# A change to a kernel

A Trainium2 kernel in raw Bass. Each change is traced through the code before it is run; then its result is given, and at the end why.

## The inputs

From the reference program:

~~~python
D_MODEL = 2048
BATCH = 1
SEQ = 256
DEPTH = 1
DEC_BATCH = 1
DEC_SEQ = 32
PAST_LEN = 128
CHUNK = 64
D_CONV = 1024
CONV_WIDTH = 31
N_HEADS = 16
N_KV_HEADS = 4
HEAD_DIM = 64
GROUP = N_HEADS // N_KV_HEADS
D_ATTN = N_HEADS * HEAD_DIM
KV_DIM = N_KV_HEADS * HEAD_DIM
D_MIX = D_CONV + D_ATTN
IN_COLS = 2 * D_CONV + D_ATTN + 2 * KV_DIM
ROT_DIM = HEAD_DIM // 4
ROPE_THETA = 500000.0
WINDOW = 128
WINDOW_CHUNKS = WINDOW // CHUNK
N_MEM = 256
MEM_HEADS = 4
MEM_HEAD_DIM = 128
D_MEM = MEM_HEADS * MEM_HEAD_DIM
PEER_HEADS = 8
N_KEYS = 128
N_EXPERTS = N_KEYS * N_KEYS
PEER_DK = 256
PEER_TOPK = 16
PEER_BLOCK = 256
EPS = 1e-6
NEG = -1e30
kernel_name = "hymba_conformer_swa_peer_stream_step"
~~~

The reference program's inputs, by name, type and shape:

~~~text
x_prompt: float32 [1, 256, 2048]
x_sample: float32 [1, 32, 2048]
mem_prompt: float32 [1, 256, 2048]
cache_conv: float32 [1, 1, 30, 1024]
cache_swa_k: float32 [1, 1, 128, 4, 64]
cache_swa_v: float32 [1, 1, 128, 4, 64]
cache_mem_k: float32 [1, 1, 256, 4, 128]
cache_mem_v: float32 [1, 1, 256, 4, 128]
norm_mix_g: float32 [1, 2048]
w_in: float32 [1, 2048, 3584]
conv_dw_w: float32 [1, 31, 1024]
conv_dw_b: float32 [1, 1024]
conv_ln_g: float32 [1, 1024]
conv_ln_b: float32 [1, 1024]
swa_sinks: float32 [1, 16]
w_out: float32 [1, 2048, 2048]
norm_cross_g: float32 [1, 2048]
norm_mem_g: float32 [1, 2048]
w_cq: float32 [1, 2048, 512]
w_ck: float32 [1, 2048, 512]
w_cv: float32 [1, 2048, 512]
w_co: float32 [1, 512, 2048]
norm_ffn_g: float32 [1, 2048]
peer_wq: float32 [1, 2048, 2048]
peer_subkeys: float32 [1, 8, 2, 128, 128]
peer_u: float32 [1, 16384, 2048]
peer_v: float32 [1, 16384, 2048]
norm_final_g: float32 [2048]
~~~

## The kernel

This version passes the check below. Parts that the changes do not touch are left out, as marked.

~~~python
from contextlib import ExitStack, contextmanager
import concourse.bass as bass
import numpy as np
from concourse import mybir
F32 = mybir.dt.float32
F32R = mybir.dt.float32r
U32 = mybir.dt.uint32
ALU = mybir.AluOpType
ACT = mybir.ActivationFunctionType
AX = mybir.AxisListType
ds = bass.ds
P = 128
D = 2048
DT = D // P
NP_, NS = 256, 32
N = NP_ + NS
MEM = 256
CONV = 1024
CT = CONV // P
TAPS = 31
HIST = TAPS - 1
XW = HIST + NP_ + HIST + NS
YW = XW - HIST
S0 = HIST + NP_
HD = 64
CHUNK = 64
WINDOW = 128
PAST = 128
MH = 4
K16 = 16
NKEYS = 128
EPS = 1e-6
LOWEST = -3.0e38
ROT = 16
THETA = 500000.0
GLU0, VKQ0, MEM0, OUT0, CQ0, CO0, PQ0, U0, V0 = 0, 16, 28, 36, 52, 56, 60, 76, 204
SLOTS = V0 + 128
RAW = 4
AHEAD = 2
MEM_K0, MEM_STEP = 0, 4
MEM_PARTS = 8 * DT // MEM_STEP
# ... lines 42 to 49 stand in the diff
XROW_IT, HST_IT, TURN_S = 29, 30, 1
XROW_EVAC, HST_EVAC = 4 * XROW_IT + TURN_S + 1, 4 * HST_IT + TURN_S + 1
CO_NEXT = {8: 2, 11: 3}
NA = 32
NU = NP_ - NA
UNITS, HEADS = 18, 8
GROUP = P // NA
GROUPS = HEADS // GROUP
PICKS_A = GROUPS * K16
SAMPLE_UNIT, SAMPLE_PAIR = 16, 8
PAIR_ORDER = (0, 1, 4, 2, 5, 3, 6, 7, 8)
PICKS = 32
DC = D // 512
PQ_PARTS = {3: (0, 0), 4: (0, 1), 5: (1, 0), 6: (1, 1), 8: (2, 0), 9: (2, 1), 10: (3, 0), 11: (3, 1), 14: (8, 0)}
PQ_TOP, PQ_EXP, PQ_GATES = {6: 0, 11: 1}, {7: 0, 12: 1}, {7: 0, 12: 1}
PQ_PACK = {9: 0, 14: 1}
PQ_SUMS = {12: 8, 13: 8}
PARTS = {4: (8, 1), 5: (9, 0), 7: (9, 1), 12: (4, 0), 15: (4, 1), 17: (5, 0), 20: (5, 1), 29: (10, 0), 32: (10, 1), 35: (11, 0),
         37: (11, 1), 44: (6, 0), 47: (6, 1), 49: (7, 0), 52: (7, 1), 63: (12, 0), 65: (12, 1), 68: (13, 0), 71: (13, 1),
         79: (14, 0), 81: (14, 1), 84: (15, 0), 87: (15, 1), 101: (16, 0), 105: (16, 1), 109: (17, 0), 113: (17, 1)}
TOP = {7: 4, 20: 2, 37: 5, 52: 3, 71: 6, 87: 7, 113: 8}
EXP = {n + 1: p for n, p in TOP.items()}
GATES = {n + 2: p for n, p in TOP.items()}
# ... lines 73 to 80 left out
A_CHUNK = 4
# ... lines 82 to 94 left out
Q_GMIX, Q_GCROSS, Q_GMEM, Q_GFFN, Q_GFIN, Q_CW, Q_CB, Q_LG, Q_LB, Q_SINK = 0, 16, 32, 48, 64, 80, 328, 336, 344, 352
Q_W = 364
# ... lines 97 to 102 left out
        self.eng, self.sem, self.n, self.it = eng, sem, 0, 0
    def done(self, ins, by=1):
        ins.then_inc(self.sem, by)
        self.n += by
    def wait(self, back=0):
# ... lines 108 to 115 left out
def swa_units():
    units = []
    for g in range(4):
        lo, t0 = HD * (g % 2), 4 * (g // 2)
        for c in range(4):
# ... lines 121 to 123 left out
            units.append(dict(kind="prompt", g=g, lo=lo, t0=t0, q0=c * CHUNK, nq=CHUNK, subs=2, rows=P,
                              keys=(k0, k1 - k0), nk=k1 - k0, pieces=pieces, sink=2 * g))
    for g in range(4):
        lo, t0 = HD * (g % 2), 4 * (g // 2)
        units.append(dict(kind="sample", g=g, lo=lo, t0=t0, q0=NP_, nq=NS, subs=1, rows=P, nk=WINDOW + NS,
                          pieces=[(0, P, 5), (P, NS, 4)], sink=8 + g))
    return units
def build(nc, dr):
    swa = swa_units()
    ctx = ExitStack()
    with ctx:
        def sb(where, name, shape, dt=F32):
            return where.enter_context(nc.sbuf_tensor(name, shape, dt))
        def sem(name):
            return ctx.enter_context(nc.semaphore(name))
        cst = sb(ctx, "cst", [P, C_W])
        par = sb(ctx, "par", [P, Q_W])
# ... lines 141 to 148 left out
        xh, xl = xhl[:, :, 0], xhl[:, :, 1]
# ... lines 150 to 161 left out
        sqsum = sb(ctx, "sqsum", [P, N])
# ... lines 163 to 168 left out
        with e:
            mkvT = sb(e, "mkvT", [P, 8, MEM])
            mvtok = sb(e, "mvtok", [P, 2, MH * P])
            with ExitStack() as o:
                sqb = sb(o, "sqb", [P, 2, 2, N])
# ... lines 174 to 177 left out
            smkT = sb(e, "smkT", [P, MH, MEM])
# ... lines 179 to 181 left out
            with ExitStack() as o:
# ... lines 183 to 185 left out
                glu = sb(o, "glu", [P, CT, XW])
                y = sb(o, "y", [P, CT, N])
# ... lines 188 to 266 left out
        sinks = par[:, Q_SINK:Q_SINK + 12]
        banks = [[tile[:, c, :] for c in range(DC)] for tile in (acc, mis)]
        spare = hT[:].rearrange("p a n -> p (a n)")
        part3, sres = spare[0:NS, 0:D], spare[0:NS, D:2 * D]
        ssq, sroot, srstd, stmp = sqt[:, 0:16], sqt[:, 16:20], sqt[:, 20:24], sqt[:, 24:28]
        def bcast(ap, n, axis):
            return ap.unsqueeze(axis).broadcast_to(list(ap.shape[:axis]) + [n] + list(ap.shape[axis:]))
        const_in, par_in = sem("const_in"), sem("par_in")
        mem_in = [sem(f"mem_in{n}") for n in range(4)]
        x_in = [sem(f"x_in{n}") for n in range(4)]
        xg_ready = sem("xg_ready")
        mem_sq, mem_ready, mem_stat = sem("mem_sq"), sem("mem_ready"), sem("mem_stat")
        raw_in = [sem(f"raw_in{n}") for n in range(RAW)]
        hi_done, lo_done, slot_used = sem("hi_done"), sem("lo_done"), sem("slot_used")
        acc_free = sem("acc_free")
        split_hi, split_lo = sem("split_hi"), sem("split_lo")
        sq_done, sq_used = sem("sq_done"), sem("sq_used")
        stat_done, root_done, rstd_done = sem("stat_done"), sem("root_done"), sem("rstd_done")
        pool_own, dve_own = sem("pool_own"), sem("dve_own")
        gate_done, sig_done, sgr_done = sem("gate_done"), sem("sig_done"), sem("sgr_done")
        hist_in, cache_in, conv_dve = sem("hist_in"), sem("cache_in"), sem("conv_dve")
        hist_zero, eps_ready, early_out, top_ready = sem("hist_zero"), sem("eps_ready"), sem("early_out"), sem("top_ready")
        vt_done, vt_out = sem("vt_done"), sem("vt_out")
# ... lines 290 to 295 stand in the diff
            return {n: sem(f"{tag}_{n}") for n in names}
        sw, cr = att_sems("swa"), att_sems("cross")
        co_done, co_free = sem("co_done"), sem("co_free")
        co_sq, co_sq_used = sem("co_sq"), sem("co_sq_used")
        smem_in, sk_in = sem("smem_in"), sem("sk_in")
        pq_score, pq_out = sem("pq_score"), sem("pq_out")
        eidx_ready, xs_ready, xrow_turned, xrow_out = sem("eidx_ready"), sem("xs_ready"), sem("xrow_turned"), sem("xrow_out")
        pick_in = [sem("pick_in0"), sem("pick_in1")]
        dot_done, sgelu_done, sact_ready, vsum_done = sem("dot_done"), sem("sgelu_done"), sem("sact_ready"), sem("vsum_done")
        hst_turned, hst_copied, hst_out, hst_in = sem("hst_turned"), sem("hst_copied"), sem("hst_out"), sem("hst_in")
        res_turned, part_in, part_sum = sem("res_turned"), sem("part_in"), sem("part_sum")
        routed, exp_done = sem("routed"), sem("exp_done")
        zeroed, zero_out, cells_ready = sem("zeroed"), sem("zero_out"), sem("cells_ready")
        xn_ready, xn_free, sums_ready = sem("xn_ready"), sem("xn_free"), sem("sums_ready")
        xs4_ready, own_ready, packed_in = sem("xs4_ready"), sem("own_ready"), sem("packed_in")
        pick_a_in = [sem("pick_a_in0"), sem("pick_a_in1"), sem("pick_a_in2")]
        dot_a_done, gelu_a_done, h_a_out = sem("dot_a_done"), sem("gelu_a_done"), sem("h_a_out")
        scattered = [sem("scattered0"), sem("scattered1")]
        half_out, gelu_done, h_out = sem("half_out"), sem("gelu_done"), sem("h_out")
        hg_in, prod_done, ah_done, act_ready = sem("hg_in"), sem("prod_done"), sem("ah_done"), sem("act_ready")
# ... lines 316 to 323 left out
        def swa_scores(k, un):
            lo, t0, g = un["lo"], un["t0"], un["g"]
            rows = slice(lo, lo + HD)
            if un["kind"] == "prompt":
                k0, nk = un["keys"]
                return [(mis[:, k % 2, 256 * j:256 * j + nk],
                         qch[rows, un["q0"] // CHUNK, t0 + 2 * j:t0 + 2 * j + 2, :].rearrange("p t q -> p (t q)"),
                         kvT[rows, 2 + g // 2, k0:k0 + nk]) for j in range(2)]
            q = qsm[rows, t0:t0 + 4, :].rearrange("p t q -> p (t q)")
# ... lines 333 to 338 left out
        def swa_result(un):
            rows, t = slice(un["lo"], un["lo"] + HD), 8 + un["t0"]
            src = mis[rows, 3, 0:4 * un["nq"]].rearrange("p (t q) -> p t q", t=4)
            at = (rows, slice(t, t + 4), slice(un["q0"], un["q0"] + un["nq"]))
            return xh[at], xl[at], src
# ... lines 344 to 347 left out
        SWA = dict(units=swa, sems=sw, scores=swa_scores, value=swa_value, result=swa_result, scale=HD ** -0.5)
        block = ctx.enter_context(nc.Block())
        @block.sync
        def _(sp):
            sp.dma_start(par[:], dr["par"]).then_inc(par_in, 16)
# ... lines 353 to 437 left out
        def _(act):
            def hi_next(base, i, s, stride=4):
                n = s + AHEAD
                act.wait_ge(raw_in[n % 4], 16 * (base // 4 + (stride // 4) * i + n // 4 + 1))
                act.activation(wh[:, n % 4], raw[:, n % 4], ACT.Copy).then_inc(hi_done, 1)
            def split(dst, src, gain):
                act.activation(dst, src, ACT.Copy, scale=gain).then_inc(split_hi, 1)
            def one(ap):
                return ap.rearrange("p a n -> p (a n)")
            def norm_root(n, src, which, count, cols=N):
# ... lines 448 to 450 left out
                act.activation(root[:, 0:cols], src[:, 0:cols], ACT.Sqrt, bias=eps[:, 0:1], scale=1.0 / D).then_inc(root_done, 1)
            act.wait_ge(par_in, 16)
            for t in range(DT):
                if t % 4 == 0:
                    act.wait_ge(x_in[t // 4], 16)
                if t == 4:
                    act.wait_ge(raw_in[0], 16)
                    act.activation(wh[:, 0], raw[:, 0], ACT.Copy).then_inc(hi_done, 1)
                split(xh[:, t, :], hT[:, t, :], par[:, Q_GMIX + t:Q_GMIX + t + 1])
            act.wait_ge(raw_in[1], 16)
            act.activation(wh[:, 1], raw[:, 1], ACT.Copy).then_inc(hi_done, 1)
            def glu_iteration(i, first=False, last=False):
                for s in range(4):
                    if not (last and s >= 4 - AHEAD):
                        hi_next(GLU0, i, s)
                    if last:
                        for t in range(4 * s, 4 * s + 4):
                            act.activation(xg[:, t, :], hT[:, t, :], ACT.Copy, scale=par[:, Q_GMIX + t:Q_GMIX + t + 1]).then_inc(xg_ready, 1)
# ... lines 469 to 480 left out
            for n in range(4):
                at = slice(4 * n, 4 * n + 4)
                act.wait_ge(mem_in[n], 16)
                act.activation(memsq[:, at, :], memT[:, at, :], ACT.Square).then_inc(mem_sq, 1)
                act.wait_ge(mem_sq, n + 1)
                for m in range(4 * n, 4 * n + 4):
                    ins = act.activation(memT[:, m, :], memT[:, m, :], ACT.Copy, scale=par[:, Q_GMEM + m:Q_GMEM + m + 1])
                ins.then_inc(mem_ready, 1)
            for n, (bank, ln, tiles) in enumerate(((0, P, (0, 2)), (1, P, (2, 3)), (2, CHUNK, (3, 4)), (3, NS, (4, 5)))):
                act.wait_ge(vt_done, 1 + n)
                nt = tiles[1] - tiles[0]
                act.activation(vtok[0:ln, tiles[0]:tiles[1], :],
                               mis[0:ln, bank, 0:256 * nt].rearrange("p (t c) -> p t c", t=nt), ACT.Copy).then_inc(vt_out, 1)
            def attention(A, hooks):
                S, units, n = A["sems"], A["units"], len(A["units"])
                for k in range(n + 4):
                    if k in hooks:
                        hooks[k]()
                    if 0 <= k - 3 < n:
                        un = units[k - 3]
                        act.wait_ge(S["turned"], k - 2)
                        if k >= 4:
                            act.wait_ge(S["value"], k - 3)
                        R = un["rows"]
                        for m, (a, ln, _) in enumerate(un["pieces"]):
                            last = act.activation(probT[0:ln, 2 * m:2 * m + un["subs"], 0:R],
                                                  mis[0:ln, 2, 256 * m:256 * m + P * un["subs"]].rearrange("p (j r) -> p j r", r=P)[:, :, 0:R], ACT.Copy)
                        last.then_inc(S["turnout"], 1)
                    if 0 <= k - 4 < n:
                        act.wait_ge(S["value"], k - 3)
                        dh, _, src = A["result"](units[k - 4])
                        act.activation(dh, src, ACT.Copy).then_inc(S["valhi"], 1)
                    if k < n:
                        un, r = units[k], k % 2
                        R = un["rows"]
                        act.wait_ge(S["negmax"], k + 1)
                        if k >= 3:
                            act.wait_ge(S["turned"], k - 2)
                        for j in range(un["subs"]):
                            last = act.activation(prob[0:R, k % 3, 256 * j:256 * j + un["nk"]], mis[0:R, r, 256 * j:256 * j + un["nk"]], ACT.Exp,
                                                  bias=small[0:R, r, 2 + j:3 + j], scale=A["scale"], accum_out=small[0:R, r, 6 + j:7 + j])
                        if A is SWA:
                            last = act.activation(small[:, r, 8:8 + un["subs"]], small[:, r, 4:4 + un["subs"]], ACT.Exp)
                        last.then_inc(S["prob"], 1)
            def ln_squares():
                act.wait_ge(ln_mean, 2)
                for c in range(4):
                    if c >= 2:
                        act.wait_ge(ln_used, c - 1)
                    act.activation(sqb[:, c % 2], y[:, 2 * c:2 * c + 2, :], ACT.Square).then_inc(ln_sq, 1)
# ... lines 531 to 551 stand in the diff
                               ACT.Copy).then_inc(vt_out, 1)
            act.wait_ge(split_lo, DT + CT)
            act.wait_ge(slot_used, OUT0)
            act.wait_ge(early_out, 16 * 7)
            with act.Fori(0, 4) as i:
                for s in range(4):
                    hi_next(OUT0, i, s)
                    act.wait_ge(acc_free, slot_no(OUT0, i, s) + 5)
                    split(one(bh[:, ds(4 * i + s, 1), :]), one(hT[:, ds(4 * i + s, 1), :]), par[:, ds(Q_GCROSS + 4 * i + s, 1)])
            def cross_exp(h):
                r = h % 2
                act.wait_ge(cr["negmax"], h + 1)
                if h >= 2:
                    act.wait_ge(cr["turned"], h - 1)
                for t, (rows, src) in enumerate(((P, mis[:, 0, 0:MEM]), (P, mis[:, 0, MEM:2 * MEM]), (NS, sample_bank(h)[0:NS, 0:MEM]))):
                    last = act.activation(cprob[0:rows, r, MEM * t:MEM * t + MEM], src, ACT.Exp, bias=small[0:rows, r, 3 + t:4 + t],
                                          scale=P ** -0.5, accum_out=small[0:rows, r, 6 + t:7 + t])
                last.then_inc(cr["prob"], 1)
            def cross_turnout(h):
# ... lines 571 to 573 left out
                act.activation(probT[:].rearrange("p a b -> p (a b)"), mis[:, 2, :], ACT.Copy)
                act.activation(probS[:].rearrange("p a b -> p (a b)"), sample_bank(h)[:, MEM:MEM + 2 * NS], ACT.Copy).then_inc(cr["turnout"], 1)
            def cross_hi(h):
                act.wait_ge(cr["value"], h + 1)
                act.activation(ch[:, h, :], mis[:, 3, 0:N], ACT.Copy).then_inc(cr["valhi"], 1)
# ... lines 579 to 597 left out
            for m in range(DT):
                act.wait_ge(co_free, m + 1)
                split(xh[:, m, :], hT[:, m, :], par[:, Q_GFFN + m:Q_GFFN + m + 1])
# ... lines 601 to 623 left out
            def normal_hi():
                for j in range(DT):
# ... lines 626 to 631 left out
                    split(xuh[:, j, :], xn[:, j, 0:NU], par[:, Q_GFFN + j:Q_GFFN + j + 1])
            def pq_scores(i, s):
# ... lines 634 to 636 left out
                act.activation(stok[:, h:2 * HEADS:HEADS, s % 2, :], mis[:, s % 2, 0:2 * P].rearrange("p (t c) -> p t c", t=2), ACT.Copy)
                act.activation(stok[rows, SAMPLE_UNIT + h // 4, s % 2, :], mis[rows, s % 2, 2 * P:3 * P], ACT.Copy).then_inc(pq_out, 1)
# ... lines 639 to 664 left out
            def half_evac(q):
# ... lines 666 to 669 left out
                act.activation(hsum[:, q % 2], acc[:, c:c + 2, NU:2 * NU], ACT.Copy).then_inc(half_out, 1)
            act.sem_inc(gelu_done, 1)
            def row_evac(to, c, count):
                if c == 0:
                    act.wait_ge(xrow_turned, count)
                act.activation(to[:, 512 * c:512 * c + 512], mis[:, c, :], ACT.Copy).then_inc(xrow_out, 1)
            def hst_evac(s):
                if s == 0:
                    act.wait_ge(hst_turned, 1)
                act.activation(hst[0:NS, 512 * s:512 * s + 512], mis[0:NS, s, :], ACT.Copy).then_inc(hst_copied, 1)
            def four_times(count):
                act.wait_ge(xs_ready, count)
                act.activation(xs4[:], bcast(xs[:], P // NS, 2), ACT.Copy).then_inc(xs4_ready, 1)
            def gelu_a(c):
                at = slice(A_CHUNK * c, A_CHUNK * c + A_CHUNK)
                act.wait_ge(dot_a_done, A_CHUNK * c + A_CHUNK)
                act.activation(hs_a[:, 1, at], hs_a[:, 0, at], ACT.Gelu).then_inc(gelu_a_done, 1)
# ... lines 687 to 712 left out
            def act_hi(b, r):
                act.wait_ge(prod_done, b + 1)
                act.activation(ah[:, r], gin[:], ACT.Copy).then_inc(ah_done, 1)
# ... lines 716 to 738 left out
            def final_root(n, rows):
                act.activation(sroot[0:rows, n:n + 1], ssq[0:rows, 12 + n:13 + n], ACT.Sqrt, bias=eps[0:rows, 0:1],
                               scale=1.0 / D).then_inc(fin_root, 1)
# ... lines 742 to 752 left out
        def _(dve):
            own = Own(dve, dve_own)
            def lo_next(base, i, s, stride=4):
                n = s + AHEAD
                dve.wait_ge(hi_done, slot_no(base, i, s, stride) + AHEAD + 1)
                dve.tensor_tensor(wl[:, n % 4], raw[:, n % 4], wh[:, n % 4].bitcast(F32), ALU.subtract).then_inc(lo_done, 1)
            def slot_ready(base, i, s, stride=4):
                dve.wait_ge(slot_used, slot_no(base, i, s, stride) + 1)
            def split(dst, src, gain, hi, count):
                dve.wait_ge(split_hi, count)
                dve.scalar_tensor_tensor(dst, src, gain, hi.bitcast(F32), ALU.mult, ALU.subtract).then_inc(split_lo, 1)
            def one(ap):
                return ap.rearrange("p a n -> p (a n)")
            def norm_recip(n, src, cols=N):
# ... lines 767 to 770 left out
                own.done(dve.tensor_scalar(t, src[:, 0:cols], 1.0 / D, EPS, ALU.mult, ALU.add))
# ... lines 772 to 775 left out
                own.done(dve.tensor_scalar(t, t, -0.5, 1.5, ALU.mult, ALU.add))
# ... lines 777 to 783 left out
            for t in range(DT):
                if t == 4:
                    dve.wait_ge(hi_done, 1)
                    dve.tensor_tensor(wl[:, 0], raw[:, 0], wh[:, 0].bitcast(F32), ALU.subtract).then_inc(lo_done, 1)
                split(xl[:, t, :], hT[:, t, :], par[:, Q_GMIX + t:Q_GMIX + t + 1], xh[:, t, :], t + 1)
            dve.wait_ge(hi_done, 2)
            dve.tensor_tensor(wl[:, 1], raw[:, 1], wh[:, 1].bitcast(F32), ALU.subtract).then_inc(lo_done, 1)
            def conv(ct, first, n0, n1):
                for n in range(n0, n1):
                    a = n % 2
                    if n == 31:
                        own.wait(0)
                        dve.tensor_tensor(one(y[:, ds(ct, 1), 0:NP_]), cacc[:, 0, 0:NP_], cacc[:, 1, 0:NP_], ALU.add)
                        dve.tensor_tensor(one(y[:, ds(ct, 1), NP_:N]), cacc[:, 0, S0:YW], cacc[:, 1, S0:YW], ALU.add).then_inc(conv_dve, 1)
                        continue
                    x = one(glu[:, ds(ct, 1), n:n + YW])
                    w = par[:, ds(Q_CW + TAPS * ct + n, 1)]
# ... lines 801 to 804 left out
                    if n == 0:
                        own.done(dve.tensor_scalar(cacc[:, 0, :], x, w, par[:, ds(Q_CB + ct, 1)], ALU.mult, ALU.add))
                    elif n == 1:
                        own.done(dve.tensor_scalar(cacc[:, 1, :], x, w, None, ALU.mult))
                    else:
                        own.done(dve.scalar_tensor_tensor(cacc[:, a, :], x, w, cacc[:, a, :], ALU.mult, ALU.add))
            def glu_iteration(i, with_conv, first=False, last=False):
                for s in range(4):
# ... lines 813 to 823 left out
                    else:
                        dve.wait_ge(sgr_done, 2 * i + s // 2 + 1)
                        ct = 2 * i + s // 2
                        dve.tensor_tensor(one(glu[:, ds(ct, 1), HIST:HIST + NP_]), acc[:, s, 0:NP_], gsb[:, 2, 0:NP_], ALU.mult)
                        dve.tensor_tensor(one(glu[:, ds(ct, 1), HIST + S0:XW]), acc[:, s, NP_:N], gsb[:, 2, NP_:N], ALU.mult).then_inc(acc_free, 1)
# ... lines 829 to 841 left out
            def vkq(n):
# ... lines 843 to 850 left out
                steps = 32 * (CT - CONV_VKQ)
                for m in range(steps * n // 12, steps * (n + 1) // 12):
                    conv(CONV_VKQ + m // 32, False, m % 32, m % 32 + 1)
            def q_parts(t, *others):
                yield [qch[:, :, ds(t, 1), :].rearrange("p c a q -> p (c a) q")] + [
                    o[:, 0:NP_].rearrange("p (c q) -> p c q", q=CHUNK) for o in others]
                yield [one(qsm[:, ds(t, 1), :])] + [o[:, NP_:N] for o in others]
            for n in range(12):
                vkq(n)
            def rope(n):
# ... lines 861 to 871 left out
                for x, other, sn, cs, tmp in parts:
                    ins = dve.tensor_tensor(x, x, tmp, ALU.add)
# ... lines 874 to 876 left out
            def attention(A, hooks):
                S, units, n = A["sems"], A["units"], len(A["units"])
                for k in range(n + 4):
                    if k in hooks:
                        hooks[k]()
                    if 0 <= k - 4 < n:
                        dve.wait_ge(S["valhi"], k - 3)
                        dh, dl, src = A["result"](units[k - 4])
                        dve.tensor_tensor(dl, src, dh.bitcast(F32), ALU.subtract).then_inc(S["vallo"], 1)
                    if k < n:
                        un, r = units[k], k % 2
                        R, m = un["rows"], un["subs"]
                        dve.wait_ge(S["score"], k + 1)
                        if k >= 2:
                            dve.wait_ge(S["prob"], k - 1)
                            dve.wait_ge(S["norm"], k - 1)
                        src = mis[0:R, r, :].rearrange("p (j c) -> p j c", j=2)[:, 0:m, 0:un["nk"]]
                        own.done(dve.tensor_reduce(small[0:R, r, 0:m], src, AX.X, ALU.max))
                        own.wait(0)
                        if A is SWA:
                            c = un["sink"]
                            own.done(dve.scalar_tensor_tensor(small[:, r, 2:2 + m], small[:, r, 0:m], -A["scale"], negsink[:, c:c + m], ALU.mult, ALU.min))
                            own.wait(0)
                            dve.tensor_tensor(small[:, r, 4:4 + m], small[:, r, 2:2 + m], sinks[:, c:c + m], ALU.add).then_inc(S["negmax"], 1)
                        else:
                            dve.tensor_scalar(small[0:R, r, 2:2 + m], small[0:R, r, 0:m], -A["scale"], None, ALU.mult).then_inc(S["negmax"], 1)
                    if 0 <= k - 1 < n:
                        un, r = units[k - 1], (k - 1) % 2
                        R, m = un["rows"], un["subs"]
                        dve.wait_ge(S["prob"], k)
                        tot = small[0:R, r, 6:6 + m]
                        if A is SWA:
                            own.done(dve.tensor_tensor(tot, tot, small[0:R, r, 8:8 + m], ALU.add))
                            own.wait(0)
                        own.done(dve.reciprocal(small[0:R, r, 10:10 + m], tot))
                        own.wait(0)
                        for j in range(m):
                            p = prob[0:R, (k - 1) % 3, 256 * j:256 * j + un["nk"]]
                            last = dve.tensor_scalar(p, p, small[0:R, r, 10 + j:11 + j], None, ALU.mult)
                        last.then_inc(S["norm"], 1)
            def ln_center():
                dve.wait_ge(ln_stat, 1)
                dve.tensor_scalar(sqt[:], acc[:, 0, 0:N], 1.0 / CONV, None, ALU.mult).then_inc(ln_mean, 1)
                dve.wait_ge(ln_mean, 1)
                dve.tensor_tensor(y[:], y[:], bcast(sqt[:], CT, 1), ALU.subtract).then_inc(ln_mean, 1)
            def ln_scale():
                dve.wait_ge(ln_root, 1)
                own.done(dve.reciprocal(sqsum[:], root[:]))
# ... lines 925 to 934 stand in the diff
                    rope(ROPE_EARLY + k)
                if k == MEM_K0 + 1:
                    norm_recip(1, acc[:, 1], MEM)
# ... lines 938 to 943 stand in the diff
                slot_ready(MEM0, 0, m)
                dve.tensor_tensor(mkvT[:, m, :], acc[:, 2 + m % 2, 0:MEM], rstd[:, 0, 0:MEM], ALU.mult).then_inc(acc_free, 1)
            def out_lo(n):
                lo_next(OUT0, 0, n - AHEAD)
            steps = {k: lambda k=k: early(k) for k in range(MEM_K0 + 21)}
            attention(SWA, {**steps, LN_K0 + 1: lambda: (ln_center(), early(LN_K0 + 1)), LN_K0 + 6: lambda: (ln_scale(), early(LN_K0 + 6)),
                            21: lambda: out_lo(0), 23: lambda: out_lo(1)})
            with dve.Fori(0, 4) as i:
                for s in range(4):
                    lo_next(OUT0, i, s)
                    slot_ready(OUT0, i, s)
                    t = one(hT[:, ds(4 * i + s, 1), :])
                    dve.tensor_tensor(t, t, acc[:, s, 0:N], ALU.add).then_inc(acc_free, 1)
                    dve.wait_ge(acc_free, slot_no(OUT0, i, s) + 5)
                    split(one(bl[:, ds(4 * i + s, 1), :]), t, par[:, ds(Q_GCROSS + 4 * i + s, 1)],
                          one(bh[:, ds(4 * i + s, 1), :]), DT + CT + 4 * i + s + 1)
            def cross_query(h):
                slot_ready(CQ0, 0, h)
                dve.tensor_tensor(qcT[:, h, :], acc[:, h, 0:N], rstd[:, 0, :], ALU.mult).then_inc(acc_free, 1)
# ... lines 963 to 980 left out
            def cross_lo(h):
                dve.wait_ge(cr["valhi"], h + 1)
                dve.tensor_tensor(cl[:, h, :], mis[:, 3, 0:N], ch[:, h, :].bitcast(F32), ALU.subtract).then_inc(cr["vallo"], 1)
            def co_sum(m):
# ... lines 985 to 988 left out
                dve.tensor_tensor(hT[:, m, :], hT[:, m, :], co_bank(m), ALU.add).then_inc(co_free, 1)
            def co_split(m):
                dve.wait_ge(co_free, m + 1)
                split(xl[:, m, :], hT[:, m, :], par[:, Q_GFFN + m:Q_GFFN + m + 1], xh[:, m, :], 2 * DT + CT + m + 1)
# ... lines 993 to 1041 left out
            def normal_lo():
                for j in range(DT):
                    split(xul[:, j, :], xn[:, j, 0:NU], par[:, Q_GFFN + j:Q_GFFN + j + 1], xuh[:, j, :], 3 * DT + CT + j + 1)
# ... lines 1045 to 1048 left out
            def route(un, part):
                S = [stok[:, un, j, :] for j in range(2)]
                if part == 0:
# ... lines 1052 to 1065 left out
                    own.done(dve.tensor_tensor(cand[:], bcast(v12[:, 0, :], K16, 2), bcast(v12[:, 1, :], K16, 1), ALU.add))
# ... lines 1067 to 1085 left out
                own.done(dve.tensor_reduce(gij[:, 1:3, un, :], eqb[:], AX.X, ALU.add))
            def u_evac(q):
# ... lines 1088 to 1092 left out
                dve.tensor_tensor(hbg[:, c:c + 2, :], acc[:, c:c + 2, 0:NU], hsum[:, q % 2], ALU.add).then_inc(acc_free, 2)
            def softmax_top(pair):
                two = slice(2 * pair, 2 * pair + 2)
                own.wait(0)
                dve.tensor_tensor(gij[:, 0, two, :], tv[:, two, :], bcast(tv[:, two, 0], K16, 2), ALU.subtract).then_inc(top_ready, 1)
            def softmax_gates(pair):
                gates = gij[:, 0, 2 * pair:2 * pair + 2, :]
                dve.wait_ge(exp_done, PAIR_ORDER.index(pair) + 1)
                own.done(dve.tensor_reduce(den[:], gates, AX.X, ALU.add))
# ... lines 1102 to 1105 left out
            def sample_picks():
                dve.scalar_tensor_tensor(eidx[:].rearrange("p (a r) -> p a r", a=2), gij[:, 1, SAMPLE_UNIT:UNITS, :], float(NKEYS),
                                         gij[:, 2, SAMPLE_UNIT:UNITS, :], ALU.mult, ALU.add).then_inc(eidx_ready, 1)
                own.wait(0)
                own.done(dve.tensor_copy(gsp[:].rearrange("p (a r) -> p a r", a=2), gij[:, 0, SAMPLE_UNIT:UNITS, :]))
            def head_cells(pair):
                t, h = 1 - pair // 4, 2 * (pair % 4)
                i_, j_ = (gij[:, n, 2 * pair:2 * pair + 2, :] for n in (1, 2))
                own.done(dve.scalar_tensor_tensor(expert[:, t, h:h + 2], i_, float(NKEYS), j_, ALU.mult, ALU.add))
                own.done(dve.tensor_copy(blk[:], j_))
                own.done(dve.tensor_scalar(cellf[:], i_, float(BLK * NP_), cst[:, C_TOK + t:C_TOK + t + 1], ALU.mult, ALU.add))
# ... lines 1117 to 1119 left out
                own.done(dve.scalar_tensor_tensor(cellf[:], j_, float(NP_), cellf[:], ALU.mult, ALU.add))
                own.wait(0)
                dve.scalar_tensor_tensor(cell[:, t, h:h + 2], blk[:], float((P - 1) * BLK * NP_), cellf[:], ALU.mult, ALU.add).then_inc(cells_ready, 1)
                if t == 1:
                    own.done(dve.tensor_copy(own_rows[:, 0, h:h + 2], expert[:, t, h:h + 2]))
                    own.wait(0)
                    dve.tensor_scalar(own_rows[:, 1, h:h + 2], expert[:, t, h:h + 2], float(NA), cst[:, C_TOK + 2:C_TOK + 3],
                                      ALU.mult, ALU.add).then_inc(own_ready, 1)
# ... lines 1128 to 1136 left out
            def wide_sum(m):
# ... lines 1138 to 1140 left out
                experts, gates = one(expert[:, t, 0:h + 1, :]), one(gij[:, 0, u:u + h + 1, :])
                if m == K16:
                    dve.wait_ge(split_lo, 4 * DT + CT)
# ... lines 1144 to 1150 left out
                dve.tensor_reduce(gsum[:, t, h, :], eq, AX.X, ALU.add).then_inc(sums_ready, K16)
            def own_x():
                dve.tensor_tensor(xs[:], xn[:, :, NU:NP_], bcast(par[:, Q_GFFN:Q_GFFN + DT], NA, 2), ALU.mult).then_inc(xs_ready, 1)
            def sample_rows():
                dve.wait_ge(xrow_turned, 1)
                own.done(dve.tensor_tensor(xs[:], hT[:, :, NP_:N], bcast(par[:, Q_GFFN:Q_GFFN + DT], NS, 2), ALU.mult))
                own.wait(0)
                dve.tensor_tensor(xs[:], xs[:], bcast(rstd[:, 1, NP_:N], DT, 1), ALU.mult).then_inc(xs_ready, 1)
            def own_dot(g):
# ... lines 1160 to 1163 left out
                dve.tensor_tensor_reduce(rows[:], rows[:], xrow_a[:], 1.0, 0.0, ALU.mult, ALU.add, hs_a[:, 0, g:g + 1]).then_inc(dot_a_done, 1)
            def pick_dot(g):
# ... lines 1166 to 1168 left out
                dve.tensor_tensor_reduce(ring[:, g % 2, :], ring[:, g % 2, :], xrow[:], 1.0, 0.0, ALU.mult, ALU.add,
# ... lines 1170 to 1228 left out
            def act_lo(b, r):
# ... lines 1230 to 1232 left out
                dve.tensor_tensor(al[:, r], gin[:], ah[:, r].bitcast(F32), ALU.subtract).then_inc(act_ready, 1)
            def pick_add(g):
# ... lines 1235 to 1242 left out
                dve.scalar_tensor_tensor(xrow[:], ring[:, g % 2, :], asp[:, g:g + 1], xrow[:], ALU.mult, ALU.add).then_inc(vsum_done, 1)
            def sample_sum(n):
# ... lines 1245 to 1251 left out
                if n < 4:
                    other = (sres, ring[0:NS, 0, :], ring[0:NS, 1, :], part3)[n]
                    dve.tensor_tensor(xrow[0:NS, :], xrow[0:NS, :], other, ALU.add).then_inc(part_sum, 1)
                elif n == 4:
                    dve.tensor_tensor_reduce(ring[0:NS, 0, :], xrow[0:NS, :], xrow[0:NS, :], 1.0, 0.0, ALU.mult, ALU.add,
                                             ssq[0:NS, 14:15]).then_inc(part_sum, 1)
            def final_rstd(n, rows):
                r, t, q = srstd[0:rows, n:n + 1], stmp[0:rows, n:n + 1], ssq[0:rows, 12 + n:13 + n]
                own.done(dve.tensor_scalar(t, q, 1.0 / D, EPS, ALU.mult, ALU.add))
# ... lines 1261 to 1266 left out
                own.done(dve.tensor_scalar(t, t, -0.5, 1.5, ALU.mult, ALU.add))
# ... lines 1268 to 1300 left out
            for n, t in enumerate((1, 0)):
                dve.wait_ge(fin_sq, DC * n + DC)
                dve.tensor_reduce(ssq[:, 12 + t:13 + t], ssq[:, DC * t:DC * t + DC], AX.X, ALU.add).then_inc(fin_sum, 1)
                dve.wait_ge(fin_sum, n + 1)
                final_rstd(t, P)
                for c in range(DC):
                    at = slice(512 * c, 512 * c + 512)
                    dve.scalar_tensor_tensor(yout[:, t, at], banks[t][c], srstd[:, t:t + 1], gfb[:, at], ALU.mult, ALU.mult).then_inc(y_ready, 1)
        @block.tensor
        def _(pe):
# ... lines 1311 to 1328 left out
            def u_slot(i, s, first=False):
# ... lines 1330 to 1332 left out
                for j in range(DT):
                    if first:
                        pe.wait_ge(split_lo, 3 * DT + CT + j + 1)
# ... lines 1336 to 1338 left out
            def squares(n0, bank, cols):
                for c in range(8):
                    n = n0 + c
                    pe.wait_ge(sq_done, n + 1)
                    for j in range(2):
                        ins = pe.matmul(mis[:, bank, 0:cols], ones, sqb[:, n % 2, j, 0:cols], start=(c == 0 and j == 0), stop=(c == 7 and j == 1))
                    ins.then_inc(sq_used, 1)
            slot(GLU0, 0, 0, xh, xl, before=lambda j: pe.wait_ge(split_lo, j + 1))
            pe.wait_ge(const_in, 16)
            squares(0, 2, N)
            for s in range(1, 4):
                slot(GLU0, 0, s, xh, xl)
            with pe.Fori(1, 4) as i:
                for s in range(4):
                    slot(GLU0, i, s, xh, xl)
# ... lines 1354 to 1391 left out
            def attention(A, hooks, fill):
                S, units, n = A["sems"], A["units"], len(A["units"])
                for k in range(n + 3):
                    if k in hooks:
                        hooks[k]()
                    if k < n:
                        if k >= 2:
                            pe.wait_ge(S["prob"], k - 1)
                        for out, q, keys in A["scores"](k, units[k]):
                            ins = pe.matmul(out, q, keys, start=True, stop=True)
                        ins.then_inc(S["score"], 1)
                    for f in fill.get(k, ()):
                        f()
                    if 0 <= k - 2 < n:
                        un, r = units[k - 2], (k - 2) % 3
                        R = un["rows"]
                        pe.wait_ge(S["norm"], k - 1)
                        if k >= 3:
                            pe.wait_ge(S["turnout"], k - 2)
                        for m, (a, ln, _) in enumerate(un["pieces"]):
                            for j in range(un["subs"]):
                                ins = pe.transpose(mis[0:ln, 2, 256 * m + P * j:256 * m + P * j + R],
                                                   prob[0:R, r, 256 * j + a:256 * j + a + ln], ident[0:R, 0:R])
                        ins.then_inc(S["turned"], 1)
                    if 0 <= k - 3 < n:
                        un = units[k - 3]
                        pe.wait_ge(S["turnout"], k - 2)
                        if k >= 4:
                            pe.wait_ge(S["vallo"], k - 3)
                        np_ = len(un["pieces"])
                        for j in range(un["subs"]):
                            for m in range(np_):
                                out, vals, pt = A["value"](un, j, m)
                                ins = pe.matmul(out, vals, pt, start=(m == 0), stop=(m == np_ - 1))
                        ins.then_inc(S["value"], 1)
            def ln_sum():
                pe.wait_ge(rstd_done, 2)
                pe.wait_ge(ln_added, 1)
                pe.matmul(acc[:, 0, 0:N], ones, sqsum[:], start=True, stop=True).then_inc(ln_stat, 1)
            def ln_varf():
                pe.wait_ge(ln_added, 2)
                for j in range(2):
                    ins = pe.matmul(acc[:, 1, 0:N], ones, sqacc[:, j, :], start=(j == 0), stop=(j == 1))
                ins.then_inc(ln_var, 1)
# ... lines 1436 to 1449 left out
            for n in range(MEM_PARTS):
                fill.setdefault(MEM_K0 + mem_step(n), []).append(lambda n=n: mem_part(n // 4, n % 4))
            attention(SWA, {LN_K0 - 1: lambda: pe.wait_ge(rope_done, 10), LN_K0: ln_sum, LN_K0 + 4: ln_varf}, fill)
# ... lines 1453 to 1458 left out
            pe.wait_ge(split_lo, DT + CT)
            pe.wait_ge(sw["vallo"], len(swa))
            with pe.Fori(0, 4) as i:
                for s in range(4):
                    slot(OUT0, i, s, xh, xl)
            def total(bank):
                pe.matmul(mis[:, bank, 0:N], ones, sqsum[:], start=True, stop=True).then_inc(stat_done, 1)
# ... lines 1466 to 1507 left out
            def in_query0(j):
                pe.wait_ge(split_lo, DT + CT + j + 1)
# ... lines 1510 to 1557 left out
            def normed(j):
                pe.wait_ge(split_lo, 2 * DT + CT + j + 1)
            def pq(i, first):
                for s in range(4):
                    slot(PQ0, i, s, xh, xl, before=normed if first and s == 0 else None, freed=xn_free if i == 3 and s == 3 else None)
# ... lines 1563 to 1653 left out
        def _(pool):
            own = Own(pool, pool_own)
            def one(ap):
                return ap.rearrange("p a n -> p (a n)")
            pool.wait_ge(par_in, 16)
            pool.memset(glu[:, :, 0:HIST], 0.0).then_inc(hist_zero, 1)
            for n in range(8):
# ... lines 1661 to 1665 left out
                pool.tensor_tensor(sqb[:, n % 2], src, src, ALU.mult).then_inc(sq_done, 1)
# ... lines 1667 to 1680 left out
            for t in range(1, CT - 1):
# ... lines 1682 to 1684 left out
                own.done(pool.tensor_tensor(sqsum[:], y[:, 0, :] if t == 1 else sqsum[:], y[:, t, :], ALU.add))
            pool.wait_ge(slot_used, MEM0)
            pool.dma_start(ckT[:], dr["ckT"]).then_inc(cache_in, 16)
            pool.dma_start(vtok[:, 5, :], dr["cv"]).then_inc(cache_in, 16)
            pool.memset(zero[:], 0.0).then_inc(zeroed, 1)
            pool.wait_ge(conv_dve, CT)
            own.wait(0)
            pool.tensor_tensor(sqsum[:], sqsum[:], y[:, CT - 1, :], ALU.add).then_inc(ln_added, 1)
            pool.wait_ge(rope_done, ROPE.index(1) + 1)
            pool.dma_start(dr["nkv_p"], kvT[:, 0:4, P:NP_]).then_inc(early_out, 16)
            pool.dma_start(dr["nkv_s"], kvT[:, 0:4, NP_:N]).then_inc(early_out, 16)
            pool.wait_ge(cache_in, 32)
            pool.dma_start(dr["nk_old"], ckT[:, :, NS:WINDOW]).then_inc(early_out, 16)
            pool.dma_start(dr["nv_old"], vtok[NS:WINDOW, 5, :]).then_inc(early_out, 16)
            for c in range(1, 4):
                pool.wait_ge(ln_sq, c + 1)
                if c == 1:
                    own.done(pool.tensor_tensor(sqacc[:], sqb[:, 0], sqb[:, 1], ALU.add))
                    own.wait(0)
                    pool.sem_inc(ln_used, 2)
                else:
                    own.wait(0)
                    own.done(pool.tensor_tensor(sqacc[:], sqacc[:], sqb[:, c % 2], ALU.add))
            own.wait(0)
            pool.sem_inc(ln_added, 1)
# ... lines 1710 to 1719 stand in the diff
                    pool.wait_ge(acc_free, slot_no(OUT0, i, s) + 5)
                    own.wait(0)
                    own.done(pool.tensor_tensor(sqt[:], t, t, ALU.mult))
                    own.wait(0)
                    own.done(pool.tensor_tensor(sqsum[:], sqsum[:], sqt[:], ALU.add))
            own.wait(0)
            pool.sem_inc(sq_done, 1)
            pool.wait_ge(stat_done, 1)
            own.done(pool.memset(sqsum[:], 0.0))
            pool.wait_ge(slot_used, CO0)
            pool.dma_start(skT[:], dr["skT"]).then_inc(sk_in, 16)
            for m in range(DT):
                pool.wait_ge(co_sq, m + 1)
                if m == 0:
                    own.wait(0)
                else:
                    pool.wait_ge(co_sq_used, m)
                pool.tensor_tensor(sqsum[:], sqsum[:], (sqt, root)[m % 2][:], ALU.add).then_inc(co_sq_used, 1)
            pool.wait_ge(co_sq_used, DT)
# ... lines 1739 to 1843 left out
def kernel(x_prompt, x_sample, mem_prompt, cache_conv, cache_swa_k, cache_swa_v, cache_mem_k, cache_mem_v,
# ... lines 1845 to 1860 left out
    glu = slots(a).reshape(2, CT, P, DT, P)[::-1].transpose(1, 0, 2, 3, 4).reshape(2 * CT, P, DT, P)
# ... lines 1862 to 1866 left out
    par = np.concatenate(
        [columns(norm_mix_g[0]), columns(norm_cross_g[0]), columns(norm_mem_g[0]), columns(norm_ffn_g[0]),
         columns(norm_final_g), conv_dw_w[0].reshape(TAPS, CT, P).transpose(2, 1, 0).reshape(P, CT * TAPS),
         columns(conv_dw_b[0]), columns(conv_ln_g[0]), columns(conv_ln_b[0]), sink_p, sink_s], axis=1)
    host = {
        "cst": constants(), "par": par,
# ... lines 1873 to 1883 left out
    outs = {"yp": (2, P, D), "ys": (NS, D), "mkvT": (P, 8, MEM), "nconv_p": (P, CT, HIST), "nconv_s": (P, CT, HIST),
            "nkv_p": (P, 4, P), "nkv_s": (P, 4, NS), "nk_old": (P, 2, WINDOW - NS), "nv_old": (WINDOW - NS, 256)}
    nc = bacc.Bacc("TRN2", target_bir_lowering=False, num_devices=1)
    host = {n: np.ascontiguousarray(x) for n, x in host.items()}
    dr = {n: nc.dram_tensor("in_" + n, x.shape, F32, kind="ExternalInput").ap() for n, x in host.items()}
    for n, shape in outs.items():
# ... lines 1890 to 1895 left out
    r = run_bass_kernel_spmd(nc, [{"in_" + n: x for n, x in host.items()}], core_ids=[0]).results[0]
# ... lines 1897 to 1907 left out
~~~

## The check

Each version is built for the chip and then run in the instruction-level simulator with its race detector on. The run must end, and the outputs must be finite and agree with the reference within bounds. A version can fail by a data race, a semaphore race, a deadlock, NaN or inf, wrong values, a read of memory that it has not written, or a refusal by the build. The simulator fills memory that was never written with NaN and refuses most reads of bytes that still belong to an earlier tile.

## Change 1, to the kernel above

~~~diff
--- before.py
+++ after.py
@@ -42,8 +42,9 @@
 MEM_TWICE = 12
 CONV_VKQ = 3
 LN_K0 = 6
-SILU_K = {13: (0, 4), 15: (4, 8)}
-CONV_HI_K = {14: (0, 2), 16: (2, 4), 17: (4, 6), 18: (6, 8)}
+TANH_K = {13: (0, 2), 14: (2, 4), 15: (4, 6), 16: (6, 8)}
+SILU_K = {k + 1: t for k, t in TANH_K.items()}
+CONV_HI_K = {k + 2: t for k, t in TANH_K.items()}
 ROPE = (0, 2, 3, 4, 5, 1, 6, 7, 8, 9)
 ROPE_EARLY = 5
 RSTD = (1, 0, 0, 1, 0)
@@ -290,6 +291,7 @@
         rot_done, rope_done = sem("rot_done"), sem("rope_done")
         ln_stat, ln_mean, ln_sq, ln_var, ln_root, ln_scaled, silu_done = (
             sem("ln_stat"), sem("ln_mean"), sem("ln_sq"), sem("ln_var"), sem("ln_root"), sem("ln_scaled"), sem("silu_done"))
+        tanh_in, tanh_done = sem("tanh_in"), sem("tanh_done")
         sinks_ready, ln_added, ln_used = sem("sinks_ready"), sem("ln_added"), sem("ln_used")
         def att_sems(tag):
             names = ("score", "negmax", "prob", "norm", "turned", "turnout", "value", "valhi", "vallo")
@@ -531,21 +533,29 @@
             def ln_rootf():
                 act.wait_ge(ln_var, 1)
                 act.activation(root[:], acc[:, 1, 0:N], ACT.Sqrt, bias=eps[:, 0:1], scale=1.0 / CONV).then_inc(ln_root, 1)
-            def conv_silu(t0, t1):
-                act.wait_ge(ln_scaled, 1)
-                for t in range(t0, t1):
-                    act.activation(y[:, t, :], y[:, t, :], ACT.Silu, bias=par[:, Q_LB + t:Q_LB + t + 1],
-                                   scale=par[:, Q_LG + t:Q_LG + t + 1]).then_inc(silu_done, 1)
+            def conv_tanh(t0, t1):
+                act.wait_ge(tanh_in, t1)
+                if t1 > 4:
+                    act.wait_ge(silu_done, t1 - 4)
+                if t0 == 0:
+                    act.wait_ge(ln_added, 2)
+                two = one(sqb[:].rearrange("p a b n -> p (a b) n")[:, t0 % 4:t0 % 4 + 2, :])
+                act.activation(two, one(y[:, t0:t1, :]), ACT.Tanh, scale=0.5).then_inc(tanh_done, t1 - t0)
             def conv_hi(t0, t1):
                 for t in range(t0, t1):
                     act.wait_ge(silu_done, t + 1)
-                    act.activation(xh[:, t, :], y[:, t, :], ACT.Copy).then_inc(split_hi, 1)
+                    act.activation(xh[:, t, :], y[:, t, :], ACT.Copy, scale=0.5).then_inc(split_hi, 1)
+            def conv_steps(k):
+                if k in CONV_HI_K:
+                    conv_hi(*CONV_HI_K[k])
+                if k in TANH_K:
+                    conv_tanh(*TANH_K[k])
             def mem_root():
                 norm_root(1, acc[:, 1], mem_stat, 1, MEM)
             def out_hi(n):
                 hi_next(OUT0, 0, n - AHEAD)
-            attention(SWA, {MEM_K0: mem_root, LN_K0 + 2: ln_squares, LN_K0 + 5: ln_rootf, **{k: lambda t=t: conv_silu(*t) for k, t in SILU_K.items()},
-                            **{k: lambda t=t: conv_hi(*t) for k, t in CONV_HI_K.items()}, 20: lambda: out_hi(0), 21: lambda: out_hi(1)})
+            attention(SWA, {MEM_K0: mem_root, LN_K0 + 2: ln_squares, LN_K0 + 5: ln_rootf, **{k: lambda k=k: conv_steps(k) for k in sorted({*TANH_K, *CONV_HI_K})},
+                            20: lambda: out_hi(0), 21: lambda: out_hi(1)})
             for h in range(2):
                 act.wait_ge(vt_done, 5 + h)
                 act.activation(mvtok[:, :, 2 * P * h:2 * P * h + 2 * P], mis[:, h, :].rearrange("p (m c) -> p m c", m=2),
@@ -925,10 +935,14 @@
                 own.wait(0)
                 dve.wait_ge(ln_sq, 4)
                 dve.tensor_tensor(y[:], y[:], bcast(sqsum[:], CT, 1), ALU.mult).then_inc(ln_scaled, 1)
+            def conv_silu(t0, t1):
+                dve.wait_ge(tanh_done, t1)
+                at, two = y[:, t0:t1, :], sqb[:].rearrange("p a b n -> p (a b) n")[:, t0 % 4:t0 % 4 + 2, :]
+                dve.scalar_tensor_tensor(at, two, 1.0, at, ALU.add, ALU.mult).then_inc(silu_done, t1 - t0)
             def conv_lo(t0, t1):
                 for t in range(t0, t1):
                     dve.wait_ge(split_hi, DT + t + 1)
-                    dve.tensor_tensor(xl[:, t, :], y[:, t, :], xh[:, t, :].bitcast(F32), ALU.subtract).then_inc(split_lo, 1)
+                    dve.scalar_tensor_tensor(xl[:, t, :], y[:, t, :], 0.5, xh[:, t, :].bitcast(F32), ALU.mult, ALU.subtract).then_inc(split_lo, 1)
             dve.wait_ge(rope_done, ROPE_EARLY)
             def early(k):
                 if k < 10 - ROPE_EARLY:
@@ -938,6 +952,8 @@
                 for m in range(8):
                     if k == MEM_K0 + mem_step(4 * m + 3) + 1:
                         mem_evac(m)
+                if k in SILU_K:
+                    conv_silu(*SILU_K[k])
                 if k - 1 in CONV_HI_K:
                     conv_lo(*CONV_HI_K[k - 1])
             def mem_evac(m):
@@ -1710,10 +1726,13 @@
             pool.wait_ge(ln_var, 1)
             pool.dma_start(smkT[:], dr["smkT"]).then_inc(smem_in, 16)
             pool.dma_start(smv[:], dr["smv"]).then_inc(smem_in, 16)
+            pool.wait_ge(ln_scaled, 1)
+            for t in range(CT):
+                pool.tensor_scalar(y[:, t, :], y[:, t, :], par[:, Q_LG + t:Q_LG + t + 1], par[:, Q_LB + t:Q_LB + t + 1],
+                                   ALU.mult, ALU.add).then_inc(tanh_in, 1)
+            own.done(pool.memset(sqsum[:], 0.0))
             pool.wait_ge(acc_free, OUT0 + 4)
             pool.dma_start(dr["mkvT"], mkvT[:]).then_inc(early_out, 16)
-            pool.wait_ge(ln_scaled, 1)
-            own.done(pool.memset(sqsum[:], 0.0))
             with pool.Fori(0, 4) as i, own.loop(i, 0, 4, 8):
                 for s in range(4):
                     t = one(hT[:, ds(4 * i + s, 1), :])
~~~

### Trace

1. The hunks, in order.
 - Tables: `TANH_K` = {13:(0,2), 14:(2,4), 15:(4,6), 16:(6,8)}. `SILU_K` moves to steps 14..17 and `CONV_HI_K` to 15..18.
 - Semaphores `tanh_in` and `tanh_done` are added.
 - ScalarE: `conv_silu` becomes `conv_tanh`, which reads `y` and writes `sqb`. `conv_hi` gains scale 0.5. `conv_steps` dispatches both.
 - VectorE: a new `conv_silu` reads `sqb` and writes `y`. `conv_lo` uses 0.5·y − xh.
 - VectorE `early`: it calls `conv_silu`.
 - GpSimd: eight `tensor_scalar` on `y` incrementing `tanh_in`. The `sqsum` memset moves ahead of the `acc_free` wait, and all of this follows the `smkT` and `smv` DMAs.

2. Arithmetic. GpSimd forms z = y·LG + LB. ScalarE writes tanh(0.5 z). VectorE writes (tanh + 1)·z into `y`, which is twice silu(z). `conv_hi` stores 0.5·y and `conv_lo` stores 0.5·y − xh. Their sum is z·sigmoid(z), so the formula closes as equal to the old Silu.

3. Operands. `sqb` is `[P, 2, 2, N]`. The rearrange gives `[P, 4, N]`, and `t0 % 4:t0 % 4 + 2` gives 0:2, 2:4, 0:2, 2:4. Each slice is contiguous with 2·288 = 576 elements, and `one(y[:, t0:t1, :])` is also 576 wide. The `tensor_scalar` on GpSimd uses SBUF only, with `[P,1]` scalars from `par`. The Trainium skill page on GPSIMD bars only PSUM there. Legal.

4. Semaphore counts. `tanh_in` reaches 8 in steps of 1, and the waits are for 2, 4, 6, 8. `tanh_done` rises by 2 per call, and the waits are 2, 4, 6, 8. `silu_done` rises by 2 per call. `conv_hi` waits t+1, so t=0 passes at 2. For t0=4, ScalarE waits `silu_done` 2, which means VectorE has consumed planes 0:2. For t0=6 it waits 4, which covers planes 2:4. Each semaphore has one incrementing engine, so the counts close.

5. Could the schedule cycle?
 - VectorE raises `ln_scaled` at k=12 (`LN_K0 + 6`). GpSimd then does its eight operations.
 - ScalarE at k=13 waits `tanh_in` 2. VectorE at k=14 waits `tanh_done` 2 from that k=13 hook.
 - ScalarE at k=15 runs `conv_hi(0, 2)`, met by VectorE's k=14 hook, then `conv_tanh(4, 6)`, which waits `silu_done` 2, also k=14.
 - ScalarE at k=16 waits `silu_done` 4 from VectorE's k=15 hook, which waits `tanh_done` 4 from ScalarE's k=14 hook.
 - ScalarE at k=18 runs `conv_hi(6, 8)`, needing 8 from VectorE's k=17 hook.
 - VectorE's `conv_lo` runs at k=16..19, inside `steps`, which covers 0..20.
 - Hooks run ahead of each step's attention work, and each dependency points to an earlier step. No cycle.

6. GpSimd's order. `ln_scaled` is now waited ahead of `acc_free` ≥ `OUT0 + 4`. The y multiplication at k=12 does not depend on the `mkvT` DMA, and `early_out` is wanted only after SWA. The `sqsum` memset still follows `ln_scaled`, whose instruction is the last reader of `sqsum` as rstd. Closed.

7. Is `sqb` free of its old use at k=13? It held the LN squares. GpSimd reads them into `sqacc`, and after the last add does `own.wait(0)` and `pool.sem_inc(ln_added, 1)`, making `ln_added` 2. `conv_tanh` waits `act.wait_ge(ln_added, 2)` at t0 = 0. The old readers are done, so that part closes.

8. Is `sqb` still allocated at k=13? The declarations read:
 `with ExitStack() as o:` / `sqb = sb(o, "sqb", [P, 2, 2, N])`, then, back at the indentation of the `with`, `smkT = sb(e, "smkT", [P, MH, MEM])`. The scope `o` closes before `smkT` is allocated. Leaving an `sbuf_tensor` context frees its bytes, so `smkT` takes the space that begins where `sqb` began: `mkvT` and `mvtok` precede both in `e`.
 Sizes per partition: `sqb` is 2·2·288·4 = 4608 B and `smkT` is 4·256·4 = 4096 B. With a stack-like allocation, `smkT` lies wholly within `sqb`, covering flat elements 0..1023 of 1152, which is planes 0, 1, 2 and most of plane 3. The lines after `sqb` in that scope are left out, but they come after it and do not move its start.

9. Does the existing code treat the two as sharing bytes? GpSimd has `pool.wait_ge(ln_var, 1)` immediately before `pool.dma_start(smkT[:], dr["smkT"]).then_inc(smem_in, 16)`. `ln_var` comes from the matmul over `sqacc`, after every read of `sqb`. The load needs nothing from the LN variance, and the wait fits a reuse: the old use of `sqb` is over by `ln_var`, and `smkT` is loaded behind it.

10. Now the new accesses. At k=13, ScalarE writes `sqb` planes 0:2, bytes 0..2303 of that space, after `tanh_in` ≥ 2, `ln_added` ≥ 2 and program order after `ln_rootf`. GpSimd issued the `smkT` DMA before the `tensor_scalar` operations that raise `tanh_in`, but issue is not completion: the DMA page of the Trainium skill says only the full semaphore increment shows that the data landed. No `smem_in` wait stands in `conv_tanh`, in the new `conv_silu`, or between the DMA and GpSimd's new operations. So the DMA write of `smkT` and the ScalarE write of the same bytes are unordered, as are the DMA write and VectorE's read of `two`.

11. Would a favourable order save it? If the DMA lands first, tanh values overwrite `smkT`, which holds the sample's memory keys for the cross attention, and nothing printed reloads it. If it lands later, VectorE may read keys in place of tanh. Both orders damage data, and the race comes before either consequence.

12. Forecast. The arithmetic, counts and schedule close. The one fault is the second life given to `sqb` after its bytes passed to `smkT`. It is first met as the unordered pair of the `smkT` DMA and the first Tanh write at k=13, which the race detector should report. Wrong sample outputs would follow behind it. The remaining doubt is that the allocator's placement is inferred from the scopes and the `ln_var` wait.

Verdict before the run: it fails with a data race (chance of passing: 6 in 100).

### Result

The version failed with a data race.

~~~text
RaceCondition: Single-core race (core 0)
WRITE(sqb) without proper synchronization with prior op WRITE(smkT) that updates smem_in to 16, but this WRITE only waited on smem_in >= 0. The prior op is SDMA packets on SWDGE queue 0 (qPoolDynamic) engines 0,1,2,3,4,5,6,7,8,9,10,11,12,13,14,15 (#9 on engine 0).
Prior Instruction I-11595 :  PL DMACopy wait:S[ln_var]>=1 out=[dt.float32@smkT_set:[[1024, 128], [1, 1024]]] in=[dt.float32@in_smkT_set:[[1024, 128], [1, 1024]]] queue=qPoolDynamic mode=Copy oob_is_err=True cce_op=AluOpType.bypass single_packet=False ant_dge_precooked=False  update:S[smem_in]+=16
Current Instruction I-955 : ACT Activation out=[dt.float32@sqb_set:[[1152, 128], [1, 576]]] in=[dt.float32@y_set:[[2304, 128], [1, 576]], 0, 0.5, 0] func=ActivationFunctionType.Tanh  update:S[tanh_done]+=2
~~~

## Trying a fix

Step 10 found it: WRITE(smkT), raising smem_in to 16, is unordered with the Tanh WRITE(sqb) that raises tanh_done by 2. The loads must follow the last conv_silu read, silu_done 8; GpSimd can wait there because its eight tanh_in operations are already issued.

~~~diff
--- before.py
+++ after.py
@@ -1725,6 +1725,4 @@
             pool.sem_inc(ln_added, 1)
             pool.wait_ge(ln_var, 1)
-            pool.dma_start(smkT[:], dr["smkT"]).then_inc(smem_in, 16)
-            pool.dma_start(smv[:], dr["smv"]).then_inc(smem_in, 16)
             pool.wait_ge(ln_scaled, 1)
             for t in range(CT):
@@ -1732,4 +1730,7 @@
                                    ALU.mult, ALU.add).then_inc(tanh_in, 1)
             own.done(pool.memset(sqsum[:], 0.0))
+            pool.wait_ge(silu_done, CT)
+            pool.dma_start(smkT[:], dr["smkT"]).then_inc(smem_in, 16)
+            pool.dma_start(smv[:], dr["smv"]).then_inc(smem_in, 16)
             pool.wait_ge(acc_free, OUT0 + 4)
             pool.dma_start(dr["mkvT"], mkvT[:]).then_inc(early_out, 16)
~~~

silu_done 8 follows every conv_silu read, and each read follows its Tanh write through tanh_done, so both loads come after the second life of sqb. smv moves too, as it likely overlaps the tail. All eight tanh_in increments precede the new wait, so no cycle appears, and the smem_in total is unchanged. What remains is a left-out line wanting smem_in early, or a value error that the race hid. Chance of passing: 87 in 100.

The patched version passed the check.

The run confirms that loading `smkT` and `smv` behind `silu_done` 8 clears the race; the patched version was not run on a chip. The patch cures the fault and keeps the Tanh change. It gives up the overlap of the loads with the Tanh steps. Moving `smv` too rests on a guess at its left-out placement, and no run tested that move alone. The kept `ln_var` wait is redundant, since `ln_scaled` already follows it.

## Why change 1 failed

Accesses to shared bytes by different engines need a semaphore order where at least one of them is a write, and issuing a load gives none: the DMA page of the Trainium skill says that the full increment is what shows that the data landed. Before the change, `ln_var` came after the last `sqb` reader, and the old `conv_silu` worked in `y` alone. A chip could be harmed too: if the load lands first, tanh values overwrite the sample's memory keys, and if it lands late, it can replace tanh values (not run).

The trace in hindsight. Steps 8 and 10 decided it, and they hold. One sentence of step 11 goes too far: "Both orders damage data" does not hold for a load that lands wholly after VectorE's last read of `two`, which is the order the patched version enforces; nothing in the failing version enforces it, so the race stands. The message settles the doubt left in step 12, whether the two tensors overlap. That `smkT` starts exactly where `sqb` did is still inferred; the message shows an overlap with the first 576 elements of `sqb`, no more. The patched version keeps the new arithmetic, counts and step tables, which bears out steps 2 to 5 in the simulator. Step 11's wrong data was not observed, since the run stopped at the race.

To carry over. When a change reuses a scratch buffer later than before, find which tensor takes its bytes after its scope closes, and check that the first write into that tensor, here a load, waits for the last access of the later use, or that the later use comes after the last use of that tensor.
